# Decoder layer with two attention branches and a 32-expert mixture

A Trainium2 kernel in Tile, and a series of changes to it. Each change is traced through the code, then its result is given.

The kernel runs 256 tokens through two attention branches, an output projection with layer norm, a router that picks four of 32 experts, and a final layer norm. The expert loop takes two experts at a time: PE gathers token columns with a selection matrix, multiplies them with the up and down weight blocks that SP loads, and scatters the result into PSUM banks that DVE adds to `acc`, while ACT and DVE evaluate the gated activation. Weight blocks of 16 KiB per partition come from `slot2()`, which steps through a list of pools, so a block waits for the readers of the tile that held its slot. PE, DVE and ACT follow the code order inside `tc.manual_schedule`, and Tile adds the waits for data and slots. The first blocks are loaded ahead of the loop, part of them into bytes that `acc` and the activation tile `y` use later.

## The inputs

The reference program's inputs, by name, type and shape:

~~~text
x: float32 [1, 256, 1024]
positions: int32 [1, 256]
w_in: float32 [1, 1024, 4840]
b_gate: float32 [1, 2048]
rms_cq: float32 [1, 384]
rms_ckv: float32 [1, 256]
w_uq: float32 [1, 384, 768]
w_ukv: float32 [1, 256, 1024]
w_o_a: float32 [1, 512, 1024]
w_o_b: float32 [1, 512, 1024]
w_out: float32 [1, 1024, 1024]
ln1_g: float32 [1, 1024]
ln1_b: float32 [1, 1024]
w_router: float32 [1, 1024, 32]
b_router: float32 [1, 32]
w_up: float32 [1, 32, 1024, 2048]
b_up: float32 [1, 32, 2048]
w_down: float32 [1, 32, 1024, 1024]
b_down: float32 [1, 32, 1024]
ln2_g: float32 [1, 1024]
ln2_b: float32 [1, 1024]
~~~

## The kernel

This version passes the check below. Parts that the changes do not touch are left out, as marked.

~~~python
import math
from contextlib import ExitStack, nullcontext
import concourse.bass as bass
import concourse.tile as tile
from concourse import mybir
from concourse.bass import ds
from concourse.masks import make_identity
from concourse._compat import with_exitstack
F32 = mybir.dt.float32
F32R = mybir.dt.float32r
BF16 = mybir.dt.bfloat16
EN = mybir.EngineType
I32 = mybir.dt.int32
AF = mybir.ActivationFunctionType
OP = mybir.AluOpType
AX = mybir.AxisListType
PSUM = bass.MemoryType.PSUM
P = 128
D = 1024
T = 256
NT = T // P
KD = D // P
AH, AD = 8, 64
NSEL = 64
BH, QL, KVL, NOPE, ROPE, VD = 8, 384, 256, 64, 32, 64
NE, TOPK, FF = 32, 4, 1024
CAP = 64
NR1, NR2, NSP = 7, 5, 3
ALPHA = 2.0 ** 0.25
LN_EPS, RMS_EPS = 1e-5, 1e-6
LIMIT, SW = 7.0, 1.702
OQA, OKA, OVA, OQI, OKI, OWI, OCQ, OCKV, OKR, OG = (
    0, 512, 1024, 1536, 2048, 2112, 2120, 2504, 2760, 2792)
NEG = -3.0e38
BIG = 1.0e30
MAGIC = 12582912.0
C1 = 6.28125
C2 = float.fromhex("0x1.fb5p-10")
C3 = 2.0 * math.pi - C1 - C2
PI_IN = 3.1415925
HALF_PI = math.pi / 2
ORDER = """
k0 tab ki qi00 qi01 kr qi10 lat0 lat1 qi11 lat2 uq00 lat3 ix00 lat4 ix10 norms uq01 ix01 causal kn kb0 vb0
uq10 ix11 kb1 sb01 sb00 vb1 qa10 uq11 sb10 tb00 qa00 qa11 ka00 tb01 ka10 tb10 tk0 mb0 tk1 ka01 qa01 mb1 ka11
sb11 tb11 mb2 va mb3 g20 sa00 g00 sa01 sa10 ta00 ta10 ta01 sa11 ta11 g01 ma0 ma1 g21 g70 g71 g40 ma2 ma3 g41
g50 g51 g10 g60 g11 | g30 g61 g31
"""
POOL = "1 4 5 10 14 15 17 18 19 21 22 29 36 38 40 41 43"
FLIP = 1
@with_exitstack
def decoder_layer(ctx: ExitStack, tc: tile.TileContext, A, dbg=None):
    nc = tc.nc
    te, ve, se, ge, sy = nc.tensor, nc.vector, nc.scalar, nc.gpsimd, nc.sync
    cst = ctx.enter_context(tc.tile_pool(name="cst", bufs=1))
    ring1 = tc.alloc_tile_pool(name="ring1", bufs=NR1)
    ps4 = ctx.enter_context(tc.tile_pool(name="ps4", bufs=2, space=PSUM))
    ps2 = ctx.enter_context(tc.tile_pool(name="ps2", bufs=2, space=PSUM))
    ps1 = ctx.enter_context(tc.tile_pool(name="ps1", bufs=2, space=PSUM))
    def pair():
        return ps4.tile([P, 2, 512], F32, name="pair")
    def bank():
        return ps2.tile([P, 512], F32, name="bank")
    def misc():
        return ps1.tile([P, 512], F32, name="misc")
    turn, seq, once = [0], [ring1], []
    def slot(dtype=F32):
        if once:
            return once.pop()
        turn[0] += 1
        pool = seq[(turn[0] - 1) % len(seq)]
        return pool.tile([P, 2048], dtype, name="w")
    def slot2():
        turn[0] += 1
        return seq[(turn[0] - 1) % len(seq)].tile([P, 4096], F32, name="w2")
    def rings(*pools):
        turn[0] = 0
        seq[:] = [p for p, n in pools for _ in range(n)]
    def dump(name, ap):
        if dbg is not None and name in dbg:
            sy.dma_start(dbg[name], ap)
    pre = tc.alloc_tile_pool(name="pre", bufs=1)
    src = tc.alloc_tile_pool(name="src", bufs=1)
    work = tc.alloc_tile_pool(name="work", bufs=2)
    att = tc.alloc_tile_pool(name="att", bufs=1)
    soon = tc.alloc_tile_pool(name="soon", bufs=1)
    xt = slot().rearrange("p (k t) -> p k t", k=KD)
    w0 = slot()
    sy.dma_start(w0[:, :D], A["w_pre"][0][:, :D])
    for i in range(4):
        sy.dma_start(xt[:, 2 * i:2 * i + 2], A["xT"][:, 2 * i:2 * i + 2])
    sy.dma_start(w0[:, D:], A["w_pre"][0][:, D:])
    tmp1 = att.tile([P, 4, T], F32, name="tmp1", tag="v", bufs=2)
    tmp2 = att.tile([P, 4, T], F32, name="tmp2", tag="v", bufs=2)
    pos_i = tmp1[:, 0].bitcast(I32)
    cc = cst.tile([P, 5], F32, name="cc")
    sy.dma_start(cc, A["consts"])
    sy.dma_start(pos_i, A["positions"].to_broadcast([P, T]))
    vecs = cst.tile([21, P], F32, name="vecs")
    sy.dma_start(vecs[0:16], A["b_gate"].rearrange("(a p) -> a p", p=P))
    sy.dma_start(vecs[16:19], A["rms_cq"].rearrange("(a p) -> a p", p=P))
    sy.dma_start(vecs[19:21], A["rms_ckv"].rearrange("(a p) -> a p", p=P))
    def load(i, k, n=2048):
        if i == 0:
            t = w0
        else:
            t = slot()
            sy.dma_start(t[:, :n], A["w_pre"][i][:, :n])
        return t[:, :n].rearrange("p (k c) -> p k c", k=k)
    xh = src.tile([P, KD, T], F32R, name="xh")
    xl = src.tile([P, KD, T], F32R, name="xl")
    flip, spare, aside = [0], [], [int(i) for i in POOL.split()]
    def part(w, a, k, to=None):
        if spare:
            hi, lo = spare[flip[0] % len(spare) if to is None else to]
        else:
            hi, lo = [att.tile([P, 1024], F32R, name=n, bufs=NSP) for n in ("wh", "wl")]
# ... lines 117 to 121 left out
        return [t.rearrange("p (k c) -> p k c", k=k) for t in (hi, lo)]
    def split(src, hi, lo):
        se.copy(hi, src)
        ve.tensor_sub(lo, src, hi.bitcast(F32))
    def mm3(out, lhs, rhs, start, stop):
        te.matmul(out, lhs[0], rhs[0], start=start, stop=False)
        te.matmul(out, lhs[0], rhs[1], start=False, stop=False)
        te.matmul(out, lhs[1], rhs[0], start=False, stop=stop)
    def mm8(out, lhs, rhs, n=KD):
        for k in range(n):
            te.matmul(out, lhs(k), rhs(k), start=(k == 0), stop=(k == n - 1))
    ident = cst.tile([P, P], F32, name="ident")
    make_identity(nc, ident)
    ones = cst.tile([P, P], F32, name="ones")
    ve.memset(ones, 1.0)
    tri = cst.tile([P, 2, P], BF16, name="tri")
# ... lines 138 to 140 left out
    iota1 = cst.tile([P, P], F32, name="iota1")
    ge.iota(iota1, pattern=[[1, P]], base=1, channel_multiplier=0,
            allow_small_or_imprecise_dtypes=True)
    mhalf = cst.tile([P, 4], F32, name="mhalf")
    ve.memset(mhalf, -0.5)
    warm = cst.tile([P, 1], F32, name="warm")
    se.activation(warm, mhalf[:, 0:1], AF.Sin)
    def rsqrt(out, in_):
        ge.tensor_tensor(out=out, in0=in_, in1=mhalf[:, :in_.shape[1]], op=OP.pow)
# ... lines 150 to 154 left out
    vecT = cst.tile([P, 21], F32, name="vecT")
# ... lines 156 to 158 left out
    def xproj(out, w):
        for k in range(KD):
            mm3(out, (w[0][:, k], w[1][:, k]), (xh[:, k], xl[:, k]), k == 0, k == KD - 1)
    swap = [(i + 16) % 32 for i in range(32)]
    def rope(ps, n, tab, outs):
        xs = soon.tile([P, 2, T], F32, name="rxs", bufs=1)
        m = soon.tile([P, 2, T], F32, name="rm", bufs=1)
        ve.stream_shuffle(xs[:, :n], ps, swap)
        ve.tensor_mul(m[:, :n], ps, tab[0])
        ge.tensor_mul(xs[:, :n], xs[:, :n], tab[1])
        for i, (o, sl) in enumerate(outs):
            (ge if i % 2 == 0 else ve).tensor_add(o, m[sl], xs[sl])
    def tab_a(n):
        return [tr_[:, i, None, :].to_broadcast([P, n, T]) for i in range(2)]
    np_all = (slice(0, P), slice(0, 2))
    def rot():
        return soon.tile([P, 2, T], F32, name="rot", bufs=5)
    def rows_of(r):
        return slice(64 * (r % 2), 64 * (r % 2) + 64)
    def scores(b, S, q, k):
        big = pair().rearrange("p a (r t) -> p r a t", t=T)
        for r in range(4):
            te.matmul(big[:, r // 2, r % 2, :S], q(r)[:, b * P:(b + 1) * P], k(r)[:, :S], start=True, stop=True)
        return big
    kim = soon.tile([P, 1, T], F32, name="kim")
    kam = soon.tile([P, 4, T], F32, name="kam")
    kbm = soon.tile([P, 8, T], F32, name="kbm")
# ... lines 186 to 188 left out
    tr_ = soon.tile([P, 2, T], F32, name="tr_")
    trb = att.tile([P, 2, 2, T], F32, name="trb", tag="p1")
    kr_in = work.tile([P, 1, T], F32, name="kr_in", tag="sq")
    wi = soon.tile([P, NT, 8], F32, name="wi")
    mbias, cbias = [[soon.tile([P, (b + 1) * P], F32, name=f"{n}{b}") for b in range(NT)] for n in ("mbias", "cbias")]
    cq = att.tile([P, 10, T], F32R, name="cq", tag="p0")
    ch, cl = cq[:, 0:5], cq[:, 5:10]
    rs = soon.tile([P, NT, 2], F32, name="rs")
    qsc = soon.tile([P, NT, 2], F32, name="qsc")
    rsk = soon.tile([P, T], F32, name="rsk")
    held = {}
    def half_proj(i, a):
        if a == 0:
            held[i] = bank().rearrange("p (a t) -> p a t", a=2), load(i, 2)
        ps, w = held[i]
        xproj(ps[:, a], part(w, a, KD))
        return ps
    def keys_first():
        for a in range(2):
            ps = half_proj(0, a)
        se.copy(kr_in, ps[:, 1:2])
        held["ki"] = ps
    def rotary_tables():
# ... lines 212 to 223 left out
        ve.scalar_tensor_tensor(rc, ang, HALF_PI, rn, op0=OP.add, op1=OP.add)
        for i, (src, j) in enumerate(((rc, 0), (ang, 0), (rc, 1), (ang, 1))):
            d = tr_[:, i] if i < 2 else trb[:, i - 2, 0]
            ve.tensor_scalar(d, src[:, j], PI_IN, -PI_IN, op0=OP.min, op1=OP.max)
            se.activation(d, d, AF.Sin)
            if i % 2:
                ve.tensor_scalar(d, d, cc[:, 2:3], None, op0=OP.mult)
    def indexer_key():
        rope(held["ki"][:, 0:1], 1, tab_a(1), [(kim, (slice(0, P), slice(0, 1)))])
    def rope_key():
        kr = work.tile([P, T], F32, name="kr", tag="sq")
# ... lines 235 to 239 left out
        wiT = work.tile([64, T], F32, name="wiT", tag="sq")
# ... lines 241 to 249 left out
    def causal():
        for b in range(NT):
            ge.memset(cbias[b], 0.0)
            ge.affine_select(out=cbias[b], in_=cbias[b], pattern=[[-1, (b + 1) * P]], compare_op=OP.is_ge,
                             fill=-BIG, base=b * P, channel_multiplier=1)
    def query(name, i, a):
        ps = half_proj(i, a)
        if a:
            held[name] = rot()
            rope(ps, 2, tab_a(2), [(held[name], np_all)])
    def key_a(g, a):
        ps = half_proj(10 + 2 * g, a)
        if a:
            rope(ps, 2, tab_a(2), [(kam[:, 2 * g:2 * g + 2], np_all)])
    def index_scores(b, g):
        S = (b + 1) * P
        if g == 0:
            held["sc", b] = soon.tile([P, T], F32, name="sc", bufs=2)
        sc, qi = held["sc", b], held["qi", g]
        bg = scores(b, S, lambda r: qi[rows_of(r), r // 2], lambda r: kim[rows_of(r), 0])
        rel = work.tile([P, 4, T], F32, name="rel", tag="pr", bufs=4)
# ... lines 271 to 279 left out
    def selection(b):
        S = (b + 1) * P
# ... lines 282 to 284 left out
        for _ in range(NSEL // 8):
            m8 = work.tile([P, 8], F32, name="m8")
# ... lines 287 to 291 left out
    def square(i):
        for b in range(NT):
            j = 0 if i < 3 else 1
            te.matmul(held["ss"][:, 2 * b + j:2 * b + j + 1], held["sq", i][:, b * P:(b + 1) * P], ones[:, 0:1],
                      start=(i == 0 and b == 0), stop=(i == 4 and b == 1))
    def latent(i):
# ... lines 298 to 303 left out
        sq = held["sq", i] = work.tile([P, T], F32, name="sq")
# ... lines 305 to 310 left out
    def latent_norms():
        square(4)
        ssv = held["ss"][:, :4].rearrange("p (b j) -> p b j", b=NT)
        for j, n in enumerate((QL, KVL)):
            ve.tensor_scalar(rs[:, :, j], ssv[:, :, j], 1.0 / n, RMS_EPS, op0=OP.mult, op1=OP.add)
        rsf = rs.rearrange("p b j -> p (b j)")
# ... lines 317 to 319 left out
        dg = held["dg"] = soon.tile([P, NT, P], F32, name="dg")
        for b in range(NT):
            ve.tensor_scalar(dg[:, b], ident, rs[:, b, 1:2], None, op0=OP.mult)
    def key_norms():
        pk = misc()
        te.matmul(pk[:, :T], ones, held["dg"].rearrange("p b t -> p (b t)"), start=True, stop=True)
        se.copy(rsk, pk[:, :T])
# ... lines 327 to 349 left out
    def value_b(b):
        if b == 0:
            held["vb"] = att.tile([P, NT, 512], F32, name="vb", tag="v", bufs=2)
        ps = bank()
        bs = slice(b * P, (b + 1) * P)
        for j in range(2):
            mm3(ps, (ch[:, 3 + j, bs], cl[:, 3 + j, bs]), [t[:, 0, 512:] for t in held["wk"][j]], j == 0, j == 1)
        se.activation(held["vb"][:, b, :], ps, AF.Copy, scale=rs[:, b, 1:2])
    def values_a():
        held["va"] = va = att.tile([P, NT, 512], F32, name="va", tag="v", bufs=2)
# ... lines 360 to 371 left out
    def softmax(name, b, q, k, bias, scale):
        S = (b + 1) * P
        bg = scores(b, S, q, k)
        pr = held[name] = work.tile([P, 4, T], F32, name="pr", bufs=4)
        st = work.tile([P, 4, 4], F32, name="st")
# ... lines 377 to 387 left out
    def softmax_a(g, b):
        softmax(("a", g, b), b, lambda r: held["qa", g][rows_of(r), r // 2],
                lambda r: kam[rows_of(r), 2 * g + r // 2], mbias,
                (AD ** -0.5, -(AD ** -0.5)))
    def softmax_b(g, b):
        softmax(("b", g, b), b, lambda r: held["qb", 2 * g + r // 2][:, r % 2], lambda r: kbm[:, 4 * g + r], cbias,
                (qsc[:, b, 0:1], qsc[:, b, 1:2]))
    def turned(br, g, b):
        if g == b == 0:
            held["to", br] = [att.tile([P, 10, T], F32, name="pT0", tag="p0")[:, :8], att.tile([P, 8, P], F32, name="pT1", tag="p1"),
                              pre.tile([P, 4, T], F32R, name=br + "h"), pre.tile([P, 4, T], F32R, name=br + "l")]
# ... lines 399 to 415 left out
    def gates(j, a):
        if a == 0:
            held["g", j] = bank().rearrange("p (a t) -> p a t", a=2), pre.tile([P, 2, T], F32, name="gT", bufs=KD), load(16 + j + j // 2, 2)
        ps, gT, w = held["g", j]
        xproj(ps[:, a], part(w, a, KD))
        se.activation(gT[:, a], ps[:, a], AF.Sigmoid, bias=vecT[:, 8 * a + j:8 * a + j + 1])
        return gT
# ... lines 423 to 453 left out
    per = ctx.enter_context(tc.tile_pool(name="per", bufs=1, reuse_waits="tile", side="right"))
    moe = ctx.enter_context(tc.tile_pool(name="moe", bufs=1, reuse_waits="tile", side="right"))
    ring2 = tc.alloc_tile_pool(name="ring2", bufs=NR2, reuse_waits="tile", side="right")
    xrows = tc.alloc_tile_pool(name="xrows", bufs=1, reuse_waits="tile", side="right")
    rings((ring1, NR1), (ring2, NR2))
    def pieces(t):
        return t[:, 0], t[:, 1]
    spare.append(pieces(per.tile([P, 2, 1024], F32R, name="sh", tag="h")))
    lnv = per.tile([96, P], F32, name="lnv")
    for n in range(3):
        sy.dma_start(lnv[32 * n:32 * n + 32], A["norms"])
    br = per.tile([NE, 1], F32, name="br")
    sy.dma_start(br, A["b_router"].rearrange("(a b) -> a b", b=1))
    brd = per.tile([NE, NE], F32, name="brd")
    ve.tensor_scalar(brd, ident[:NE, :NE], br, None, op0=OP.mult)
    lnx = per.tile([P, 16], F32, name="lnx")
    sy.dma_start(lnx, A["ln1_up"])
    wr = per.tile([P, KD, NE], F32, name="wr")
    sy.dma_start(wr, A["w_router"].rearrange("(k p) e -> p k e", p=P))
    def bias_parts(name, g, out):
        rows = A["b_" + name].rearrange("e (c n) -> (e c) n", n=512)
        raw = per.tile([96, 512], F32, name="braw")
        for i in range(3):
            sy.dma_start(raw[32 * i:32 * i + 32], rows[32 * g:32 * g + 32])
        if name == "up":
            ge.tensor_scalar(raw, raw, cc[:96, 3:4], None, op0=OP.add)
        three_parts(raw, out)
    def three_parts(raw, out):
        ge.tensor_copy(out, raw)
        ge.tensor_sub(raw, raw, out)
        for i in (1, 2):
            ge.tensor_copy(out[32 * i:32 * i + 32], raw[32 * i:32 * i + 32])
        ge.tensor_sub(raw[64:], raw[64:], out[64:])
        ge.tensor_copy(out[64:], raw[64:])
    bup = {}
    bdn = per.tile([96, 2, 512], BF16, name="bdown")
    def next_bup(g):
        bup[g] = per.tile([96, 512], BF16, name="bup", bufs=2)
        bias_parts("up", g, bup[g])
    lnp = per.tile([96, P], BF16, name="lnp")
    pick = per.tile([96, 32], BF16, name="pick")
    for i in range(3):
        ve.tensor_copy(pick[32 * i:32 * i + 32], ident[32 * i:32 * i + 32, 32 * i:32 * i + 32])
    fold = per.tile([P, NE], F32, name="fold")
    for i in range(4):
        ve.tensor_copy(fold[32 * i:32 * i + 32], ident[32 * i:32 * i + 32, 32 * i:32 * i + 32])
    spare.append(pieces(moe.tile([P, 2, 1024], F32R, name="sy", tag="y")))
    spare.append(pieces(per.tile([P, 2, 1024], F32R, name="sacc", tag="acc")))
    def router_tables():
        pt = misc()
        te.transpose(pt[:, :32], lnv[:32], ident[:32, :32])
        lnT = per.tile([P, 32], F32, name="lnT")
# ... lines 506 to 508 left out
        wg = per.tile([P, KD, NE], F32, name="wg")
        ge.tensor_mul(wg, wr, lnT[:, 0:8, None].to_broadcast([P, KD, NE]))
        ge.tensor_mul(wr, wr, lnT[:, 8:16, None].to_broadcast([P, KD, NE]))
        part_sums = per.tile([P, 2, NE], F32, name="part_sums")
        for i, t in enumerate((wg, wr)):
            ve.reduce_sum(out=part_sums[:, i], in_=t.rearrange("p k e -> p e k"), axis=AX.X)
        pt = misc()
# ... lines 516 to 518 left out
        rt = per.tile([P, 2, NE], F32, name="rt")
# ... lines 520 to 522 left out
    def half(c):
        return slice(512 * c, 512 * c + 512)
    uo = [pair() for _ in range(NT)]
    def w_out(j, b, w):
        bs = slice(b * P, (b + 1) * P)
        for c in range(2):
            mm3(uo[b][:, c], (mixed_h[j % 2][:, bs], mixed_l[j % 2][:, bs]), (w[0][:, 0, half(c)], w[1][:, 0, half(c)]),
                j == 0, j == KD - 1)
    for name in later:
        steps[name]()
    src.release()
    wg, rt, lnT = router_tables()
    aside.clear()
    flip[0] = FLIP
    mixed_h, mixed_l = [None] * 2, [None] * 2
    for j in range(KD):
# ... lines 539 to 541 left out
        w = part(wo, j % 2, KD)
        for a, o in enumerate((oa, ob)):
            for k in range(4):
                mm3(ps[:, a], (w[0][:, 4 * a + k], w[1][:, 4 * a + k]), (o[0][:, k], o[1][:, k]),
# ... lines 546 to 555 left out
        if j == 3:
            xr = xrows.tile([P, NT, D], F32, name="xr")
            for b in range(NT):
                sy.dma_start(xr[:, b, :], A["x"][b * P:(b + 1) * P, :])
        m = [moe.tile([P, T], F32R, name="m" + n, tag="pm" if n == "h" else "pgT", bufs=2) for n in "hl"]
        split(t[:, 0], *m)
# ... lines 562 to 568 left out
    def bn(src, b, c):
        if c == 0:
            stats[b] = moe.tile([P, 2, 6], F32, name="bs", bufs=2)
        ve.bn_stats(out=stats[b][:, c], in_=src)
    def moments(b):
        mv = moe.tile([P, 2], F32, name="mv", bufs=2)
        ve.bn_aggr(out=mv, in_=stats[b])
        rstd = moe.tile([P, 1], F32, name="rstd", bufs=2)
        ve.tensor_scalar(rstd, mv[:, 1:2], LN_EPS, None, op0=OP.add)
        rsqrt(rstd, rstd)
        return mv[:, 0:1], rstd
    def center(dst, src, c, mean, gb):
        ve.scalar_tensor_tensor(dst, src, mean, gb(0, c), op0=OP.subtract, op1=OP.mult)
    def scale(dst, c, rstd, gb):
        ve.scalar_tensor_tensor(dst, dst, rstd, gb(1, c), op0=OP.mult, op1=OP.add)
    def shift_of(mean, rstd):
        shift = moe.tile([P, 1], F32, name="shift", bufs=2)
        ge.tensor_mul(shift, mean, rstd)
        ge.tensor_scalar(shift, shift, -1.0, None, op0=OP.mult)
        return shift
    def scale_shift_aside(dst, c, gb):
        ge.tensor_mul(dst, dst, gb(0, c))
        ge.tensor_add(dst, dst, gb(1, c))
    stats = [None] * NT
    h = per.tile([P, NT, D], F32, name="h")
    lgb = [misc() for _ in range(NT)]
    lgp = [t[:, T:T + NE] for t in lgb]
    uT = moe.tile([P, KD, T], F32, name="uT", tag="y")
    lg = per.tile([P, NT, NE + 4], F32, name="lg")
    ve.memset(lg[:, :, NE:], 3.0e38)
    msk = per.tile([P, NT, NE], BF16, name="msk")
    gate = per.tile([P, NT, NE], F32, name="gate")
    def residual(ps, b, c):
        ve.scalar_tensor_tensor(h[:, b, half(c)], xr[:, b, half(c)], ALPHA, ps, op0=OP.mult, op1=OP.add)
    def transpose_u(b, c):
        pt = bank().rearrange("p (k t) -> p k t", k=4)
        for k in range(4):
            te.transpose(pt[:, k, :], h[:, b, (4 * c + k) * P:(4 * c + k + 1) * P], ident)
        se.copy(uT[:, 4 * c:4 * c + 4, b * P:(b + 1) * P], pt)
    def logits(b, c):
        for i in range(4):
            te.matmul(lgb[b][32 * i:32 * i + 32, :P], wg[:, 4 * c + i, :], uT[:, 4 * c + i, b * P:(b + 1) * P],
                      start=(c == 0), stop=(c == 1))
    def sum_logits(b):
        s4 = moe.tile([P, P], F32, name="s4", tag="pgT", bufs=2)
        se.copy(s4, lgb[b][:, :P])
        te.matmul(lgp[b], s4, fold, start=True, stop=True)
    def choose(b, mean, rstd):
        ve.scalar_tensor_tensor(lg[:, b, :NE], rt[:, 0], mean, lgp[b], op0=OP.mult, op1=OP.add)
        ve.scalar_tensor_tensor(lg[:, b, :NE], lg[:, b, :NE], rstd, rt[:, 1], op0=OP.mult, op1=OP.add)
        m8 = per.tile([P, 8], F32, name="m8", bufs=2)
        ve.max(out=m8, in_=lg[:, b])
        rep = moe.tile([P, NE + 4], F32, name="rep", bufs=2)
# ... lines 622 to 624 left out
    def gates_of(b, m8):
        sm = moe.tile([P, 4], F32, name="sm", bufs=2)
# ... lines 627 to 632 left out
    def select(e0):
        pm = moe.tile([P, NT, 2, CAP], F32, name="pm", bufs=2)
        for b in range(NT):
            ve.tensor_tensor(out=pm[:, b], in0=iota1[:, None, :CAP].to_broadcast([P, 2, CAP]),
                             in1=slot1[:, b, e0:e0 + 2, None].to_broadcast([P, 2, CAP]), op=OP.is_equal)
        return pm
    def shift_scale(dst, src, k, act):
        if act:
            se.activation(dst, src, AF.Identity, bias=lnx[:, 8 + k:9 + k], scale=lnx[:, k:k + 1])
        else:
            ve.tensor_scalar(dst, src, lnx[:, k:k + 1], lnx[:, 8 + k:9 + k], op0=OP.mult, op1=OP.add)
    def columns(b, k):
        return h[:, b].rearrange("p (k q i) -> p k i q", k=4, i=2)[:, k // 2, k % 2]
    def gather(pm, kk, some=(0, 4)):
        pt = misc().rearrange("p (k s) -> p k s", k=4)
        for k4 in range(*some):
            k = 4 * kk + k4
            for b in range(NT):
                te.matmul(pt[:, k4], columns(b, k), pm[:, b].rearrange("p e s -> p (e s)"),
                          start=(b == 0), stop=(b == NT - 1))
        return pt
    def gathered(pt, kk, act):
        xg = moe.tile([P, 4, P], F32, name="xg", bufs=2)
        for k4 in range(4):
            shift_scale(xg[:, k4], pt[:, k4], 4 * kk + k4, act(k4))
        return xg
    def put_bias(out, rows, n, stride):
        for i in range(2):
            m = n + stride * i
            te.matmul(out[64 * i:64 * i + 64], pick[:, m:m + 1].to_broadcast([96, CAP]), rows, start=True, stop=False)
    def bias_up(ea, up):
        for c in range(4):
            put_bias(up[c % 2][:, c // 2], bup[ea // 8], 4 * (ea % 8) + c, 4)
            yield
    slot1 = per.tile([P, NT, NE], F32, name="slot1")
    nblk_i = per.tile([P, NE + 1], I32, name="nblk_i")
    def count_blocks():
# ... lines 670 to 672 left out
        cnt = per.tile([P, NE], F32, name="cnt")
        ve.tensor_copy(cnt, pc)
        nblk = per.tile([P, NE + 1], F32, name="nblk")
# ... lines 676 to 680 left out
    with tc.manual_schedule(engines={EN.PE, EN.DVE, EN.Activation}):
# ... lines 682 to 697 left out
        for c in range(2):
            bn(hb(1, c), 1, c)
        st.append(moments(1))
        sum_logits(0)
        for c in range(2):
# ... lines 703 to 705 left out
        def idle_work(n):
            for _ in range(n):
                te.matmul(keep, tri[:96, 1], bup[0], start=True, stop=True)
        def normalise(b, c):
            se.activation(hb(b, c), hb(b, c), AF.Identity, bias=shift[b], scale=st[b][1])
# ... lines 711 to 720 left out
        te.matmul(pr[:, 0:NE], tri[:, 0], msk[:, 0], start=True, stop=True)
        te.matmul(pr[:, NE:2 * NE], tri[:, 1], msk[:, 0], start=True, stop=False)
        for _ in fill:
            pass
        idle_work(2)
        te.matmul(pr[:, NE:2 * NE], tri[:, 0], msk[:, 1], start=False, stop=True)
        idle_work(4)
        ve.scalar_tensor_tensor(slot1, pr[:, :2 * NE].rearrange("p (b e) -> p b e", b=NT), 1.0, msk,
                                op0=OP.add, op1=OP.mult)
        pm0 = select(0)
        xg0 = moe.tile([P, 4, P], F32, name="xg", bufs=2)
        firsts = [gather(pm0, 0, (2 * i, 2 * i + 2)) for i in range(2)]
        for k4 in range(4):
            shift_scale(xg0[:, k4], firsts[k4 // 2][:, k4], k4, k4 % 2 == 0)
        for b in range(NT):
            normalise(b, 1)
        for b in range(NT):
            gates_of(b, top[b])
    dump("gate", gate)
    dump("slot1", slot1)
    acc = per.tile([P, NT, D], F32, name="acc")
    ring1.release()
    xrows.release()
    ring2.release()
    def home(name, side):
        return ctx.enter_context(tc.tile_pool(name=name, bufs=1, reuse_waits="tile", side=side))
    left = [home(f"left{i}", "left") for i in range(5)]
    one1 = home("one1", "left")
    right = [home(f"right{i}", "right") for i in range(3)]
    one2 = home("one2", "right")
    right.append(home("right3", "right"))
    homes = [right[3], right[1], left[1], left[2], left[0], left[3], left[4], right[2], right[0]]
    rings(*((p, 1) for p in homes))
    def add_rows(b, c, ps):
        ve.tensor_add(acc[:, b, half(c)], acc[:, b, half(c)], ps)
    def sigmoid(up, c, y):
        se.activation(y[:, 1, half(c)], up[c][:, 0], AF.Sigmoid, scale=SW)
    def swiglu(up, c, y):
        li, sg = y[:, 0, half(c)], y[:, 1, half(c)]
        ve.tensor_scalar(li, up[c][:, 1], LIMIT + 1.0, 1.0 - LIMIT, op0=OP.min, op1=OP.max)
        ve.scalar_tensor_tensor(sg, up[c][:, 0], LIMIT, sg, op0=OP.min, op1=OP.mult)
        ve.scalar_tensor_tensor(li, sg, LIMIT / (1.0 + math.exp(-SW * LIMIT)), li, op0=OP.min, op1=OP.mult)
    def transpose_y(y, q, room):
        aT = y[:, 1].rearrange("p (j s) -> p j s", j=8)
        yv = y[:, 0].rearrange("s (a p i) -> s a i p", a=2, i=4)
        pt = room.rearrange("p (j s) -> p j s", j=4)
        for j in range(4):
            te.transpose(pt[:, j], yv[:, q, j, :], ident)
        se.copy(aT[:, 4 * q:4 * q + 4], pt)
        return aT
    def up_view(e):
        return A["w_up"][e].rearrange("(k p i) f -> p k (i f)", p=P, i=2)
    def down_view(e):
        return A["w_down"][e].rearrange("(a p i) f -> p a (i f)", p=P, i=4)
    def spread(v, c, ps, last=True):
        for a in range(4):
            j = 8 * v + 4 * c + a
            te.matmul(ps[:, a * P:(a + 1) * P], pick[:, j:j + 1].to_broadcast([96, P]), lnp,
                      start=(a == 0), stop=(last and a == 3))
        return ps
    def last_norm(at):
        for i in range(4):
            se.copy(at[:, i], spread(2 + i // 2, i % 2, misc()))
        return at
    def scaled_residual():
        for c in range(2):
            g = spread(0, c, misc())
            for b in range(NT):
                ve.scalar_tensor_tensor(acc[:, b, half(c)], h[:, b, half(c)], ALPHA, g, op0=OP.mult, op1=OP.mult)
    def halves_of(t):
        return t[:, :2048], t[:, 2048:]
    def fetch_up(e, k, t):
        sy.dma_start(t, up_view(e)[:, k, :])
        return halves_of(t)
    def fetch_down(e, a, t):
        sy.dma_start(t, down_view(e)[:, a, :])
        return halves_of(t)
    early = {}
    parts_at = [[one2.tile([P, 2048], F32, name="w"), acc.rearrange("p b d -> p (b d)")],
                [one1.tile([P, 2048], F32, name="w"), moe.tile([P, 2048], F32, name="wy", tag="y")]]
    def fetch_half(e, i):
        sy.dma_start(parts_at[e][i], halves_of(up_view(e)[:, KD // 2 - 1])[i])
    in_order = ctx.enter_context(tc.manual_schedule(engines={EN.SP}))
    for n, (f, e, k) in enumerate([(fetch_up, i, k) for k in range(KD // 2 - 1) for i in range(2)]
                                  + [(fetch_down, 0, 0), (fetch_down, 1, 0), (fetch_down, 0, 1)]):
        early[f, e, k] = f(e, k, slot2())
        for at, h_e, h_i in ((1, 0, 0), (5, 0, 1), (6, 1, 0), (7, 1, 1)):
            if n == at:
                fetch_half(h_e, h_i)
    for e in range(2):
        early[fetch_up, e, KD // 2 - 1] = parts_at[e]
    def fetch(f, e, k):
        return early.pop((f, e, k)) if (f, e, k) in early else f(e, k, slot2())
    def parts(y, dn, gs, c):
        se.activation(y[:, 0, half(c)], dn[c], AF.Copy, scale=gs)
        ve.scalar_tensor_tensor(y[:, 1, half(c)], dn[c], gs, y[:, 0, half(c)].bitcast(F32),
                                op0=OP.mult, op1=OP.subtract)
    def parts_of(dn, gs):
        y = moe.tile([P, 2, FF], F32R, name="yp", tag="y")
        for c in range(2):
            parts(y, dn, gs, c)
        return y
    def scatter(out, b, c, pT, y, start, stop=True):
        for a in range(2):
            te.matmul(out, pT[:, b, :], y[:, a, half(c)], start=(start and a == 0), stop=(stop and a == 1))
    def slots_of(ea, pm):
        pT = moe.tile([P, NT, P], F32R, name="pgT", bufs=2)
        gs = moe.tile([P, 1], F32, name="gsl", bufs=2)
        pt = bank()
        for b in range(NT):
            te.transpose(pt[:, P * b:P * b + P], pm[:, b].rearrange("p e s -> p (e s)"), ident)
        for b in range(NT):
            te.matmul(pt[:, 2 * P:2 * P + 2], pm[:, b].rearrange("p e s -> p (e s)"), gate[:, b, ea:ea + 2],
                      start=(b == 0), stop=(b == NT - 1))
        se.copy(pT, pt[:, :2 * P].rearrange("p (b t) -> p b t", b=NT))
# ... lines 836 to 838 left out
    def add_scattered(ea, b, pT, y):
        for c in range(2):
            pa = misc()
            if ea == 0:
                spread(1, c, pa, last=False)
            scatter(pa, b, c, pT, y, ea > 0)
            add_rows(b, c, pa)
    order = tc.manual_schedule(engines={EN.PE, EN.DVE, EN.Activation})
    with order:
        pm, up, xg = pm0, up0, [xg0, None]
        before = None
        def up_products(up, ws, k):
            for c in range(4):
                for i in range(2):
                    te.matmul(up[c % 2][64 * i:64 * i + 64, c // 2], xg[k // 4][:, k % 4, 64 * i:64 * i + 64],
                              ws[i][:, 512 * c:512 * c + 512], start=False, stop=(k == KD - 1))
        def down_products(dn, aT, ws, a, cs=(0, 1), js=(0, 1)):
            for c in cs:
                for j in js:
                    for i in range(2):
                        te.matmul(dn[c][64 * i:64 * i + 64, :], aT[:, 2 * a + j, 64 * i:64 * i + 64],
                                  ws[i][:, D * j + 512 * c:D * j + 512 * c + 512], start=False, stop=(a == 3 and j == 1))
        def bias_down(ea, dn, c):
            put_bias(dn[c], bdn[:, ea // 16], 2 * (ea % 16) + c, 2)
        for ea in range(0, NE - 4, 2):
            for k in range(KD):
                if ea == 0 and k == 2:
                    xg[1] = gathered(gather(pm, 1), 1, lambda k4: k4 % 2 == 0)
                if k % 2 == 0:
                    ws = [fetch(fetch_up, ea + i, k // 2) for i in range(2)]
                up_products(up, [w[k % 2] for w in ws], k)
                if ea == 0 and k == 4:
# ... lines 871 to 879 left out
            y = moe.tile([P, 2, FF], F32, name="y")
            for c in range(2):
                sigmoid(up, c, y)
            swiglu(up, 0, y)
            next_a = gather(next_pm, 0)
            dn = [bank(), bank()]
            aT = transpose_y(y, 0, misc())
            xg = [gathered(next_a, 0, lambda k4: True), None]
            swiglu(up, 1, y)
            for c in range(2):
                bias_down(ea, dn, c)
            for a in range(4):
                if a % 2 == 0:
                    ws = [fetch(fetch_down, ea + i, a // 2) for i in range(2)]
                down_products(dn, aT, [w[a % 2] for w in ws], a)
                if a == 0:
                    transpose_y(y, 1, misc())
                    xg[1] = gathered(gather(next_pm, 1), 1, lambda k4: False)
                    if ea == 0:
                        scaled_residual()
            y = parts_of(dn, gs)
            before = pT, y
            pm, up = next_pm, [pair(), pair()]
            for _ in bias_up(ea + 2, up):
                pass
        ea, eb = NE - 4, NE - 2
        gb2 = one1.tile([P, 2048], F32, name="w").rearrange("p (v n) -> p v n", v=4)
        yb = one2.tile([P, 2048], F32, name="w").rearrange("p (a n) -> p a n", a=2)
        wup = {(e, k): fetch_up(e, k, slot2()) for p in (ea, eb) for k in range(KD // 2) for e in (p, p + 1)}
        wdn = {(e, a): fetch_down(e, a, slot2()) for p, a in ((ea, 0), (ea, 1), (eb, 0)) for e in (p, p + 1)}
        for e in (eb, eb + 1):
            wdn[e, 1] = halves_of(slot2())
            sy.dma_start(wdn[e, 1][0], halves_of(down_view(e)[:, 1])[0])
        for c, js in ((0, slice(0, 2)), (1, slice(0, 1)), (1, slice(1, 2))):
            for e in (eb, eb + 1):
                to, of = [t.rearrange("p (j f) -> p j f", j=2)[:, js, half(c)] for t in
                          (wdn[e, 1][1], halves_of(down_view(e)[:, 1])[1])]
                sy.dma_start(to, of)
        ups = lambda p, k: [wup[p + i, k // 2][k % 2] for i in range(2)]
        downs = lambda p, a: [wdn[p + i, a // 2][a % 2] for i in range(2)]
        for k in range(KD):
            up_products(up, ups(ea, k), k)
            if k in (1, 2):
                add_scattered(ea - 2, k - 1, *before)
            if k == 3:
                next_pm = select(eb)
            if k == 4:
                slots_a = slots_of(ea, pm)
            if k == 5:
                last_norm(gb2)
        y = moe.tile([P, 2, FF], F32, name="y")
        for c in range(2):
            sigmoid(up, c, y)
        swiglu(up, 0, y)
        next_a = gather(next_pm, 0)
        aT = transpose_y(y, 0, misc())
        xg = [gathered(next_a, 0, lambda k4: True), None]
        swiglu(up, 1, y)
        next_a = gather(next_pm, 1)
        up = [pair(), pair()]
        for _ in bias_up(eb, up):
            pass
        xg[1] = gathered(next_a, 1, lambda k4: False)
        def bring(c):
            for b in range(NT):
                te.matmul(halves[c][b], ident, acc[:, b, half(c)], start=True, stop=False)
        for k in range(KD):
            up_products(up, ups(eb, k), k)
# ... lines 948 to 954 left out
        for c in range(2):
            sigmoid(up, c, yb)
            swiglu(up, c, yb)
        dn = [bank(), bank()]
        for c in range(2):
            bias_down(ea, dn, c)
        down_products(dn, aT, downs(ea, 0), 0)
        room = pair()
        aTb = transpose_y(yb, 0, room[:, 0])
        down_products(dn, aT, downs(ea, 1), 1)
        transpose_y(yb, 1, room[:, 1])
        for a in (2, 3):
            down_products(dn, aT, downs(ea, a), a)
        y = parts_of(dn, slots_a[1])
        dn = [pair()[:, 0], room[:, 0]]
        for c in range(2):
            bias_down(eb, dn, c)
        pT, gs = slots_b
        for a in range(3):
            down_products(dn, aTb, downs(eb, a), a)
            if a == 0:
                halves.append([bank() for _ in range(NT)])
                bring(1)
                for c in range(2):
                    for b in range(NT):
                        scatter(halves[c][b], b, c, slots_a[0], y, False, False)
        down_products(dn, aTb, downs(eb, 3), 3, (0,))
        yp = moe.tile([P, 2, FF], F32R, name="yp", tag="y")
        parts(yp, dn, gs, 0)
        for j in range(2):
            down_products(dn, aTb, downs(eb, 3), 3, (1,), (j,))
        for b in range(NT):
            scatter(halves[0][b], b, 0, pT, yp, False)
        bn(halves[0][0], 0, 0)
        parts(yp, dn, gs, 1)
        bn(halves[0][1], 1, 0)
        for b in range(NT):
            scatter(halves[1][b], b, 1, pT, yp, False)
    def final(src, at):
        gb = lambda i, c: at[:, 2 * i + c]
        rows = slot2()[:, :2048].rearrange("p (b d) -> p b d", b=NT)
        dst = lambda b, c: rows[:, b, half(c)]
        bn(src(0, 1), 0, 1)
        st = [moments(0)]
        bn(src(1, 1), 1, 1)
        shift = shift_of(*st[0])
        se.activation(dst(0, 1), src(0, 1), AF.Identity, bias=shift, scale=st[0][1])
        scale_shift_aside(dst(0, 1), 1, gb)
        st.append(moments(1))
        center(dst(0, 0), src(0, 0), 0, st[0][0], gb)
        scale(dst(0, 0), 0, st[0][1], gb)
        for c in range(2):
            center(dst(1, c), src(1, c), c, st[1][0], gb)
            scale(dst(1, c), c, st[1][1], gb)
        for b, c in ((0, 0), (1, 0), (0, 1), (1, 1)):
            sy.dma_start(A["out"][b * P:(b + 1) * P, half(c)], dst(b, c))
    with tc.manual_schedule(engines={EN.PE, EN.DVE, EN.Activation}):
        final(lambda b, c: halves[c][b], gb2)
        for b in range(NT):
            for c in range(2):
                se.copy(acc[:, b, half(c)], halves[c][b])
    def more(e, base):
        sl = moe.tile([P, NT], F32, name="sl")
        gt = moe.tile([P, NT], F32, name="gt")
        ve.tensor_copy(sl, slot1[:, :, ds(e, 1)].rearrange("p b o -> p (b o)"))
        ve.tensor_copy(gt, gate[:, :, ds(e, 1)].rearrange("p b o -> p (b o)"))
        bu = slot2()[0:1, :2048]
        sy.dma_start(bu, A["b_up"][ds(e, 1), :])
        bd = slot2()[0:1, :D]
        sy.dma_start(bd, A["b_down"][ds(e, 1), :])
        ve.tensor_scalar(sl, sl, float(base), None, op0=OP.subtract)
        ve.tensor_scalar(bu[:, D:], bu[:, D:], 1.0, None, op0=OP.add)
        pm, pg = [moe.tile([P, NT, P], F32, name=n, tag="pm", bufs=2) for n in ("pm", "pg")]
# ... lines 1028 to 1031 left out
        for kk in range(KD // 4):
            xg = moe.tile([P, 4, P], F32, name="xg", bufs=2)
            xgs.append(xg)
            pt = misc().rearrange("p (k s) -> p k s", k=4)
            for k4 in range(4):
# ... lines 1037 to 1044 left out
        pgT = moe.tile([P, NT, P], F32, name="pgT", bufs=2)
# ... lines 1046 to 1049 left out
        for k in range(KD):
            if k % 2 == 0:
                t2 = slot2()
                sy.dma_start(t2, w_up_rows[ds(e * (KD // 2) + k // 2, 1)].rearrange("a p f -> p (a f)"))
            t = halves_of(t2)[k % 2]
            for c in range(4):
                te.matmul(up[c % 2][:, c // 2], xgs[k // 4][:, k % 4], t[:, 512 * c:512 * c + 512], start=False, stop=(k == KD - 1))
        y = moe.tile([P, 2, FF], F32, name="y")
# ... lines 1058 to 1065 left out
        for a in range(4):
            if a % 2 == 0:
                t2 = slot2()
                sy.dma_start(t2, w_dn_rows[ds(e * 2 + a // 2, 1)].rearrange("a p f -> p (a f)"))
            t = halves_of(t2)[a % 2]
            for j in range(2):
                for c in range(2):
# ... lines 1073 to 1091 left out
    with tc.If(most > 1):
        at = slot2()[:, :2048].rearrange("p (v n) -> p v n", v=4)
        for b in range(NT):
            bn(acc[:, b, half(0)], b, 0)
        final(lambda b, c: acc[:, b, half(c)], last_norm(at))
_INS = ["x", "positions", "b_gate", "rms_cq", "rms_ckv", "ln1_g", "ln1_b", "w_router", "b_router",
        "w_up", "b_up", "w_down", "b_down", "ln2_g", "ln2_b"]
def _pack(inputs):
    import numpy as np
    w_in, w_uq, w_ukv = (np.asarray(inputs[n])[0] for n in ("w_in", "w_uq", "w_ukv"))
    def rows(w):
        return w.reshape(w.shape[0] // P, P, -1).transpose(1, 0, 2)
    def flat(*parts):
        b = np.concatenate([a.reshape(P, -1) for a in parts], axis=1)
        out = np.zeros((P, 2048), b.dtype)
        out[:, :b.shape[1]] = b
        return out
# ... lines 1109 to 1112 left out
    def two(base, c):
        return wi[:, :, [base + 64 * h + d for h in (2 * c, 2 * c + 1) for d in mixed]]
    def pair(base, g):
        return flat(two(base, 2 * g), two(base, 2 * g + 1))
# ... lines 1117 to 1129 left out
    blocks += [flat(*(ub[:, :, 4 * g + 2 * i:4 * g + 2 * i + 2] for i in range(2))) for g in range(2)]
    blocks.append(flat(ukv[:, :, [c for h in range(8) for c in r(128 * h, 64)]
                           + [c for h in range(8) for c in r(128 * h + 64, 64)]]))
    for g in range(2):
        blocks += [pair(OQA, g), pair(OKA, g)]
    blocks += [flat(wi[:, 4 * i:4 * i + 4, OVA:OVA + 512]) for i in range(2)]
    for m in range(4):
        blocks.append(flat(*(w[:, :, P * j:P * j + P] for j in (2 * m, 2 * m + 1) for w in (oa, ob))))
        blocks += [flat(*(wi[:, :, OG + D * a + P * j:OG + D * a + P * j + P] for a in range(2)))
                   for j in (2 * m, 2 * m + 1)]
# ... lines 1140 to 1162 left out
def kernel(**inputs):
# ... lines 1164 to 1167 left out
    A = {n: nc.dram_tensor(n, a.shape, mybir.dt.from_np(a.dtype), kind="ExternalInput").ap()
         for n, a in arrays.items()}
    A["out"] = nc.dram_tensor("out", (T, D), F32, kind="ExternalOutput").ap()
# ... lines 1171 to 1175 left out
~~~

## The check

Each version is built for the chip and then run in the instruction-level simulator with its race detector on. The run must end, and the outputs must be finite and agree with the reference within bounds. A version can fail by a data race (a PSUM bank conflict among them), a semaphore race, a deadlock, NaN or inf, wrong values, a read of memory that it has not written, or a refusal by the build. The simulator fills memory that was never written with NaN and refuses most reads of bytes that still belong to an earlier tile. Tile gives a tile its slot at its first write; tiles of one tag take their slots in the order in which the code first writes them, while other ready work may be reordered; a deadlock over slots is found when the kernel is built.

## Change 1, to the kernel above

~~~diff
--- before.py
+++ after.py
@@ -26,6 +26,7 @@
 NE, TOPK, FF = 32, 4, 1024
 CAP = 64
 NR1, NR2, NSP = 7, 5, 3
+NL2, NX2 = 5, 3
 ALPHA = 2.0 ** 0.25
 LN_EPS, RMS_EPS = 1e-5, 1e-6
 LIMIT, SW = 7.0, 1.702
@@ -742,15 +743,12 @@
     ring1.release()
     xrows.release()
     ring2.release()
-    def home(name, side):
-        return ctx.enter_context(tc.tile_pool(name=name, bufs=1, reuse_waits="tile", side=side))
-    left = [home(f"left{i}", "left") for i in range(5)]
-    one1 = home("one1", "left")
-    right = [home(f"right{i}", "right") for i in range(3)]
-    one2 = home("one2", "right")
-    right.append(home("right3", "right"))
-    homes = [right[3], right[1], left[1], left[2], left[0], left[3], left[4], right[2], right[0]]
-    rings(*((p, 1) for p in homes))
+    ring3 = ctx.enter_context(tc.tile_pool(name="ring3", bufs=NL2, reuse_waits="tile"))
+    one1 = ctx.enter_context(tc.tile_pool(name="one1", bufs=1, reuse_waits="tile"))
+    ringx = ctx.enter_context(tc.tile_pool(name="ringx", bufs=NX2, reuse_waits="tile", side="right"))
+    one2 = ctx.enter_context(tc.tile_pool(name="one2", bufs=1, reuse_waits="tile", side="right"))
+    ring4 = ctx.enter_context(tc.tile_pool(name="ring4", bufs=1, reuse_waits="tile", side="right"))
+    rings((ring4, 1), (ring3, 3), (ringx, NX2), (ring3, NL2 - 3))
     def add_rows(b, c, ps):
         ve.tensor_add(acc[:, b, half(c)], acc[:, b, half(c)], ps)
     def sigmoid(up, c, y):
@@ -795,20 +793,15 @@
     def fetch_down(e, a, t):
         sy.dma_start(t, down_view(e)[:, a, :])
         return halves_of(t)
-    early = {}
-    parts_at = [[one2.tile([P, 2048], F32, name="w"), acc.rearrange("p b d -> p (b d)")],
-                [one1.tile([P, 2048], F32, name="w"), moe.tile([P, 2048], F32, name="wy", tag="y")]]
-    def fetch_half(e, i):
-        sy.dma_start(parts_at[e][i], halves_of(up_view(e)[:, KD // 2 - 1])[i])
-    in_order = ctx.enter_context(tc.manual_schedule(engines={EN.SP}))
-    for n, (f, e, k) in enumerate([(fetch_up, i, k) for k in range(KD // 2 - 1) for i in range(2)]
-                                  + [(fetch_down, 0, 0), (fetch_down, 1, 0), (fetch_down, 0, 1)]):
-        early[f, e, k] = f(e, k, slot2())
-        for at, h_e, h_i in ((1, 0, 0), (5, 0, 1), (6, 1, 0), (7, 1, 1)):
-            if n == at:
-                fetch_half(h_e, h_i)
-    for e in range(2):
-        early[fetch_up, e, KD // 2 - 1] = parts_at[e]
+    ahead = [(fetch_up, i, k) for k in range(KD // 2) for i in range(2)][:-2]
+    ahead += [(fetch_down, i, a) for a in range(2) for i in range(2)][:NL2 + NX2 + 1 - len(ahead)]
+    early = {(f, e, k): f(e, k, slot2()) for f, e, k in ahead}
+    late = [[one2.tile([P, 2048], F32, name="w"), acc.rearrange("p b d -> p (b d)")],
+            [one1.tile([P, 2048], F32, name="w"), moe.tile([P, 2048], F32, name="wy", tag="y")]]
+    for i in range(2):
+        for t, src in zip(late[i], halves_of(up_view(i)[:, KD // 2 - 1])):
+            sy.dma_start(t, src)
+        early[fetch_up, i, KD // 2 - 1] = late[i]
     def fetch(f, e, k):
         return early.pop((f, e, k)) if (f, e, k) in early else f(e, k, slot2())
     def parts(y, dn, gs, c):
~~~

The change replaces the single-buffer `home` pools with `ring3`, `ringx` and `ring4` in a new rotation, drops the fixed SP order, and issues the half-block loads of `late` after all of `early`'s. Two things are to be checked: whether each `slot2()` tile gets a slot whose earlier readers precede its need, and whether the loads into `acc` and `wy` follow those bytes' earlier users.

`seq` has nine entries: `ring4`, three `ring3`, three `ringx`, two `ring3`. `ahead` holds six up blocks and 5 + 3 + 1 - 6 = 3 down blocks, so `early` fills nine empty slots, on the bytes that the `home` pools had; the released pools' readers need no expert block. At `ea == 0` only down block (1, 1) calls `slot2()`: turn 10, the `ring4` slot of up block (0, 0), read at `k` 0 and 1. Each later pair takes 12 tiles as PE uses them, and the last 24, `wup` then `wdn`, are also listed in PE's reading order. Tile n + 9 therefore takes the slot of tile n, whose matmuls come first. With SP free, one pool's tiles are still written in code order.

`acc` shares its single buffer with `sacc`, and `wy` shares tag `y` with `sy` and `uT`. `sacc` and `sy` hold weight parts for the projections; `uT` is read in `logits`. None of those readers needs an expert block, so the loads follow them. `up_products` reads `acc` and `wy` at `k` 7, ahead of `sigmoid`, the first write of `y`, and of `scaled_residual`.

Verdict: it passes the check.

Result: the version passed the check.

## Change 2, on top of change 1

~~~diff
--- before.py
+++ after.py
@@ -793,15 +793,13 @@
     def fetch_down(e, a, t):
         sy.dma_start(t, down_view(e)[:, a, :])
         return halves_of(t)
-    ahead = [(fetch_up, i, k) for k in range(KD // 2) for i in range(2)][:-2]
-    ahead += [(fetch_down, i, a) for a in range(2) for i in range(2)][:NL2 + NX2 + 1 - len(ahead)]
+    ahead = [(fetch_up, i, k) for k in range(KD // 2) for i in range(2)][:-1]
+    ahead += [(fetch_down, i, 0) for i in range(2)]
     early = {(f, e, k): f(e, k, slot2()) for f, e, k in ahead}
-    late = [[one2.tile([P, 2048], F32, name="w"), acc.rearrange("p b d -> p (b d)")],
-            [one1.tile([P, 2048], F32, name="w"), moe.tile([P, 2048], F32, name="wy", tag="y")]]
-    for i in range(2):
-        for t, src in zip(late[i], halves_of(up_view(i)[:, KD // 2 - 1])):
-            sy.dma_start(t, src)
-        early[fetch_up, i, KD // 2 - 1] = late[i]
+    late = [acc.rearrange("p b d -> p (b d)"), moe.tile([P, 2048], F32, name="wy", tag="y")]
+    for t, src in zip(late, halves_of(up_view(1)[:, KD // 2 - 1])):
+        sy.dma_start(t, src)
+    early[fetch_up, 1, KD // 2 - 1] = late
     def fetch(f, e, k):
         return early.pop((f, e, k)) if (f, e, k) in early else f(e, k, slot2())
     def parts(y, dn, gs, c):
~~~

The change loads seven up blocks and two down blocks ahead into the ring's nine slots, and keeps only expert 1's last up block in `acc` and `wy`. Two things are to be checked: whether `up_products` reads both halves of `late` before `scaled_residual` and `swiglu` overwrite those bytes, and whether the later `fetch_down` calls take slots whose readers come earlier in the PE order.

`late` is now `acc` and `wy`, the two halves of up block (1, 3). In pair 0, `w[k % 2]` makes `up_products` read `acc` at `k` 6 and `wy` at `k` 7. The next tile of tag `y`, which has one buffer, is first written by `sigmoid`, whose input `up` is complete only after `k` 7; `swiglu` comes behind it. `scaled_residual` is called after `down_products` with `a == 0`, so its DVE writes to `acc` wait for PE reads that stand earlier in PE's order and need nothing from DVE's later work. Both halves are read before either overwrite.

`ahead` is seven up blocks and down blocks (0, 0) and (1, 0): nine tiles for nine slots, in PE's reading order. Down blocks (0, 1) and (1, 1) are turns 10 and 11, `ring4` and the first `ring3` entry. They reuse the slots of up blocks (0, 0) and (1, 0), read at `k` 0 and 1. Every later tile likewise reuses the slot nine turns back. `gb2` and `yb` are the only tiles of `one1` and `one2`.

Verdict: it passes the check.

Result: the version passed the check.

## Change 3, on top of change 1

~~~diff
--- before.py
+++ after.py
@@ -26,7 +26,7 @@
 NE, TOPK, FF = 32, 4, 1024
 CAP = 64
 NR1, NR2, NSP = 7, 5, 3
-NL2, NX2 = 5, 3
+NL2, NX2, N42 = 5, 2, 2
 ALPHA = 2.0 ** 0.25
 LN_EPS, RMS_EPS = 1e-5, 1e-6
 LIMIT, SW = 7.0, 1.702
~~~

The change lowers `NX2` from three to two, leaving eight ring slots and two down blocks loaded ahead, and defines `N42`, which no line uses. Two things are to be checked: whether the eight-entry rotation gives every `slot2()` tile a slot freed by readers ahead of its own use, and whether `one2` and `ring4`, at their shifted addresses, wait for the released pools' last readers.

`seq` becomes `ring4`, three `ring3`, two `ringx`, two `ring3`: eight entries for 1 + 5 + 2 slots. `ahead` keeps six up blocks, and the slice 5 + 2 + 1 - 6 leaves two down blocks, so `early` fills eight empty slots. Down blocks (0, 1) and (1, 1) of pair 0 are turns 9 and 10 and reuse the slots of up blocks (0, 0) and (1, 0), read at `k` 0 and 1. Thirteen pairs take 12 tiles each and the final block 24, all in PE's reading order. Tile n + 8 thus waits only for matmuls ahead of its own.

On the right side `ringx` is 32 KiB, `one2` 8 and `ring4` 16. These 56 KiB lie inside the 72 that the three pools took in the version it starts from. `ring2` and `xrows` held the first 48. Their readers are the projection's weight splits and `residual`, which reads `xr`; neither needs an expert block, and their own loads stand earlier in the code. With `reuse_waits="tile"` the first load into each tile waits for the users of its own bytes, and no wait leads back.

Verdict: it passes the check.

Result: the version passed the check.

## Change 4, on top of change 2

~~~diff
--- before.py
+++ after.py
@@ -26,7 +26,7 @@
 NE, TOPK, FF = 32, 4, 1024
 CAP = 64
 NR1, NR2, NSP = 7, 5, 3
-NL2, NX2 = 5, 3
+NL2, NX2, N42 = 5, 2, 2
 ALPHA = 2.0 ** 0.25
 LN_EPS, RMS_EPS = 1e-5, 1e-6
 LIMIT, SW = 7.0, 1.702
@@ -744,11 +744,10 @@
     xrows.release()
     ring2.release()
     ring3 = ctx.enter_context(tc.tile_pool(name="ring3", bufs=NL2, reuse_waits="tile"))
-    one1 = ctx.enter_context(tc.tile_pool(name="one1", bufs=1, reuse_waits="tile"))
+    one = ctx.enter_context(tc.tile_pool(name="one", bufs=1, reuse_waits="tile"))
     ringx = ctx.enter_context(tc.tile_pool(name="ringx", bufs=NX2, reuse_waits="tile", side="right"))
-    one2 = ctx.enter_context(tc.tile_pool(name="one2", bufs=1, reuse_waits="tile", side="right"))
-    ring4 = ctx.enter_context(tc.tile_pool(name="ring4", bufs=1, reuse_waits="tile", side="right"))
-    rings((ring4, 1), (ring3, 3), (ringx, NX2), (ring3, NL2 - 3))
+    ring4 = ctx.enter_context(tc.tile_pool(name="ring4", bufs=N42, reuse_waits="tile", side="right"))
+    rings((ring4, N42), (ring3, 3), (ringx, NX2), (ring3, NL2 - 3))
     def add_rows(b, c, ps):
         ve.tensor_add(acc[:, b, half(c)], acc[:, b, half(c)], ps)
     def sigmoid(up, c, y):
@@ -894,8 +893,11 @@
             for _ in bias_up(ea + 2, up):
                 pass
         ea, eb = NE - 4, NE - 2
-        gb2 = one1.tile([P, 2048], F32, name="w").rearrange("p (v n) -> p v n", v=4)
-        yb = one2.tile([P, 2048], F32, name="w").rearrange("p (a n) -> p a n", a=2)
+        kept = seq[turn[0] % len(seq):] + seq[:turn[0] % len(seq)]
+        kept.remove(ringx)
+        seq[:], turn[0] = kept, 0
+        gb2, yb = halves_of(ringx.tile([P, 4096], F32, name="w2"))
+        gb2, yb = gb2.rearrange("p (v n) -> p v n", v=4), yb.rearrange("p (a n) -> p a n", a=2)
         wup = {(e, k): fetch_up(e, k, slot2()) for p in (ea, eb) for k in range(KD // 2) for e in (p, p + 1)}
         wdn = {(e, a): fetch_down(e, a, slot2()) for p, a in ((ea, 0), (ea, 1), (eb, 0)) for e in (p, p + 1)}
         for e in (eb, eb + 1):
@@ -906,6 +908,7 @@
                 to, of = [t.rearrange("p (j f) -> p j f", j=2)[:, js, half(c)] for t in
                           (wdn[e, 1][1], halves_of(down_view(e)[:, 1])[1])]
                 sy.dma_start(to, of)
+        yp = one.tile([P, 2, FF], F32R, name="yp")
         ups = lambda p, k: [wup[p + i, k // 2][k % 2] for i in range(2)]
         downs = lambda p, a: [wdn[p + i, a // 2][a % 2] for i in range(2)]
         for k in range(KD):
@@ -970,7 +973,6 @@
                     for b in range(NT):
                         scatter(halves[c][b], b, c, slots_a[0], y, False, False)
         down_products(dn, aTb, downs(eb, 3), 3, (0,))
-        yp = moe.tile([P, 2, FF], F32R, name="yp", tag="y")
         parts(yp, dn, gs, 0)
         for j in range(2):
             down_products(dn, aTb, downs(eb, 3), 3, (1,), (j,))
~~~

The change gives `ring4` two buffers and `ringx` two, replaces `one1` and `one2` with `one` for the last `yp`, and puts `gb2` and `yb` in one `ringx` tile. Two things are to be checked: whether that tile's slot at `last_norm(gb2)` is freed by readers ahead of that write in the fixed orders, and whether `kept` matches the slots left to `slot2()`.

A tile gets its slot at its first write, and the tile behind `gb2` and `yb` is first written by the `se.copy` of `last_norm(gb2)`, at `k == 5` of pair `ea`. After 167 turns `kept` starts at index 5; one `ringx` is removed and the other stays at index 0 of eight. So `wup[ea, 0]`, `wup[eb, 0]` and `wdn[ea, 0]` go to `ringx`, all written earlier in the code. The first two fill its two slots, and the third takes over from `wup[ea, 0]` after `k` 1. The copy then needs the slot of `wup[eb, 0]` or `wdn[ea, 0]`, whose matmuls come after `last_norm` in PE's fixed order.

PE cannot reach them. `last_norm` calls `spread` four times, and `misc()` has two banks. Both stay held because the first copy has no slot, so the third `spread` waits for a bank and every later matmul waits behind it. The circle is closed.

By count `kept` matches nine slots less one. In the tag's order, though, the `gb2` tile comes last, behind three loads in two slots.

Verdict: it deadlocks.

Result: the version deadlocked.

~~~text
DeadlockException: Deadlock detected!
Tile w2_5845 (needed by I-5983, InstTensorCopy from kernel.py::780) is waiting for a slot of tag 'w2' (without tag= or offset=, a tile's tag is its name) of pool 'ringx' (bufs=2); all of that tag's slots are held by w2_5862, w2_5878.
Tile misc_5990 (needed by I-5991, InstMatmult from kernel.py::775) is waiting for a slot of tag 'misc' (without tag= or offset=, a tile's tag is its name) of pool 'ps1' (bufs=2); all of that tag's slots are held by misc_5978, misc_5984.
Tile w2_5874 (needed by I-5875, InstDMACopy from kernel.py::790) is waiting for a slot of tag 'w2' (without tag= or offset=, a tile's tag is its name) of pool 'ring3' (bufs=5); all of that tag's slots are held by w2_5858, w2_5860, w2_5864, w2_5866, w2_5872.
[cut]
~~~
